# A change to a kernel

A Trainium2 kernel in raw Bass. Each change is traced through the code before it is run; then its result is given, and at the end why.

## The inputs

From the reference program:

~~~python
D_MODEL = 1024
BATCH = 1
SEQ = 256
DEPTH = 2
GRID_W = 64
CTX_LEN = 256
RMS_EPS = 1e-6
N_MOD = 9
D_FF = 2816
POOL_WINDOWS = (2, 4, 8, 16)
POOL_GROUPS = len(POOL_WINDOWS)
POOL_DIM = D_MODEL // 2
POOL_GROUP_DIM = POOL_DIM // POOL_GROUPS
MLA_HEADS = D_MODEL // 128
QK_NOPE_DIM = 64
QK_ROPE_DIM = 32
QK_HEAD_DIM = QK_NOPE_DIM + QK_ROPE_DIM
V_HEAD_DIM = 64
Q_LORA_RANK = 768
KV_LORA_RANK = 256
ROPE_AXIS_DIM = QK_ROPE_DIM // 2
ROPE_THETA = 10000.0
ATTN_SCALE = 1.0 / math.sqrt(QK_HEAD_DIM)
QBLOCK = 128
AB_IN_DIM = POOL_DIM + Q_LORA_RANK + KV_LORA_RANK + QK_ROPE_DIM
AB_OUT_DIM = POOL_DIM + MLA_HEADS * V_HEAD_DIM
CONV_DIM = D_MODEL
CONV_WIDTH = 3
N_EVEN = (DEPTH + 1) // 2
N_ODD = DEPTH // 2
kernel_name = 'hybrid_pool_mla_shortconv_dit_block'
_drawn_inputs = setup_inputs
def setup_inputs(seed: int = 0) -> dict:
    key = jax.random.key(seed)
    ks = jax.random.split(key, 24)
    def nrm(k, shape, scale):
        return jax.random.normal(k, shape, jnp.float32) * scale
    D, F = D_MODEL, D_FF
    return {
        'x': nrm(ks[0], (BATCH, SEQ, D), 1.0),
        'c': nrm(ks[1], (BATCH, D), 1.0),
        'ctx': nrm(ks[2], (BATCH, CTX_LEN, D), 1.0),
        'c_ctx': nrm(ks[3], (D,), 1.0),
        'norm_g': 1.0 + nrm(ks[4], (DEPTH, 3, D), 0.02),
        'w_mod': nrm(ks[5], (DEPTH, D, N_MOD * D), 0.5 * D ** -0.5),
        'b_mod': nrm(ks[6], (DEPTH, N_MOD * D), 0.02),
        'ffn_w_gate': nrm(ks[7], (DEPTH, 2, D, F), D ** -0.5),
        'ffn_w_up': nrm(ks[8], (DEPTH, 2, D, F), D ** -0.5),
        'ffn_w_down': nrm(ks[9], (DEPTH, 2, F, D), F ** -0.5),
        'ab_w_in': nrm(ks[10], (N_EVEN, D, AB_IN_DIM), D ** -0.5),
        'pool_w': nrm(ks[11], (N_EVEN, POOL_GROUPS, POOL_GROUP_DIM, POOL_GROUP_DIM), POOL_GROUP_DIM ** -0.5),
        'pool_scale': 1.0 + nrm(ks[12], (N_EVEN, POOL_DIM), 0.1),
        'q_norm_g': 1.0 + nrm(ks[13], (N_EVEN, Q_LORA_RANK), 0.02),
        'w_uq': nrm(ks[14], (N_EVEN, Q_LORA_RANK, MLA_HEADS * QK_HEAD_DIM), Q_LORA_RANK ** -0.5),
        'kv_norm_g': 1.0 + nrm(ks[15], (N_EVEN, KV_LORA_RANK), 0.02),
        'w_ukv': nrm(ks[16], (N_EVEN, KV_LORA_RANK, MLA_HEADS * (QK_NOPE_DIM + V_HEAD_DIM)), KV_LORA_RANK ** -0.5),
        'ab_w_out': nrm(ks[17], (N_EVEN, AB_OUT_DIM, D), AB_OUT_DIM ** -0.5),
        'conv_w_in': nrm(ks[18], (N_ODD, D, 3 * CONV_DIM), D ** -0.5),
        'conv_w': nrm(ks[19], (N_ODD, CONV_WIDTH, CONV_DIM), CONV_WIDTH ** -0.5),
        'conv_w_out': nrm(ks[20], (N_ODD, CONV_DIM, D), CONV_DIM ** -0.5),
        'final_norm_g': 1.0 + nrm(ks[21], (D,), 0.02),
    }
def setup_inputs(seed=0):
    import zlib
    import numpy as np
    out = dict(_drawn_inputs(seed))
    spreads = {}
    factors = {'ctx': 4.654,
     'norm_g': 3.898,
     'q_norm_g': 8.0,
     'w_uq': 2.669,
     'kv_norm_g': 8.0,
     'final_norm_g': 2.765}
    for name, (base, spread) in spreads.items():
        noise = np.random.default_rng([zlib.crc32(name.encode()), seed]).standard_normal(out[name].shape)
        drawn = base * np.exp(spread * noise) if base else spread * noise
        out[name] = __import__('jax').numpy.asarray(drawn.astype(out[name].dtype))
    for name, factor in factors.items():
        out[name] = (out[name] * factor).astype(out[name].dtype)
    return out
~~~

## The kernel

This version passes the check below. Parts that the changes do not touch are left out, as marked.

~~~python
import numpy as np
import concourse.bass as bass
from concourse import mybir
from contextlib import ExitStack
D, T, FF = 1024, 256, 2816
P = 128
KT = D // P
STEPS = FF // (2 * P)
BLOCK = 3
CH = 2048
RING = 3
MIX_CHUNKS, CONV_CHUNKS = 16, 16
HEADS, NOPE, ROPE, VD = 8, 64, 32, 64
QR, KVR = 768 // P, 256 // P
PAIRS = HEADS // 2
EPS = 1e-6
ATTN_SCALE = 1.0 / float(np.sqrt(NOPE + ROPE))
WINDOWS = (2, 4, 8, 16)
PAD = 8
PW = T + 2 * PAD
# ... lines 21 to 31 left out
MIX, CONV = 33, 115
# ... lines 33 to 48 left out
def build(nc, stream, w_mod, x_h, x_g, params, consts, inv_count, out):
    f32, f32r = mybir.dt.float32, mybir.dt.float32r
    ALU, ACT, AX = mybir.AluOpType, mybir.ActivationFunctionType, mybir.AxisListType
    ADD, SUB, MUL = ALU.add, ALU.subtract, ALU.mult
    place = [16512]
    def sb(name, shape, dt, at=None):
        size = 4 * int(np.prod(shape[1:]))
        if at is None:
            at = place[0]
            place[0] += (size + 31) // 32 * 32
        t = nc.alloc_sbuf_tensor_at(name, shape, dt, offset=at)
        where[name] = at
        return t
    where = {}
    raw = sb("raw", [P, RING, CH], f32)
# ... lines 64 to 71 stand in the diff
    silu = sb("silu", [P, 4 * T], f32)
    prod = sb("prod", [P, 4 * T], f32)
    mix_hi = sb("mix_hi", [P, KT, T], f32r)
    mix_lo = sb("mix_lo", [P, KT, T], f32r)
    kvn_hi = sb("kvn_hi", [P, KVR, 2 * T], f32r)
    kvn_lo = sb("kvn_lo", [P, KVR, 2 * T], f32r)
    region_q = sb("cq", [P, 10 * T], f32)
    region_kv = sb("ckv_region", [P, 8 * T], f32)
    std = sb("std", [P, T], f32)
    rstd = sb("rstd", [P, T], f32)
    par = sb("par", [P, N_PARAM], f32)
    con = sb("con", [P, P + 2 * T], f32)
    ones = sb("ones", [P, P], f32)
# ... lines 85 to 87 left out
    eps = sb("eps", [P, 1], f32)
# ... lines 89 to 98 left out
    cq = region_q[:, 0:QR * T].rearrange("p (k t) -> p k t", k=QR)
    q_f = sb("q_f", [P, 2 * T], f32, where["cq"])
    rope_a = sb("rope_a", [P, 2 * T], f32, where["cq"] + 8 * T)
    rope_b = sb("rope_b", [P, 2 * T], f32, where["cq"] + 16 * T)
    q_hi = sb("q_hi", [P, 2 * T], f32r, where["cq"] + 24 * T)
    q_lo = sb("q_lo", [P, 2 * T], f32r, where["cq"] + 32 * T)
    ckv = region_kv[:, 0:4 * T].rearrange("p (k t) -> p k t", k=KVR)
    ckv_sq = region_kv[:, 4 * T:8 * T].rearrange("p (k t) -> p k t", k=KVR)
    k_hi = sb("k_hi", [P, 2, 2 * T], f32r, where["ckv_region"])
    k_lo = sb("k_lo", [P, 2, 2 * T], f32r, where["ckv_region"] + 16 * T)
    context_sq = sb("context_sq", [P, KT, T], f32, where["mix_hi"])
    cq_sq = sb("cq_sq", [P, QR, T], f32, where["mix_hi"])
    inv_cnt = sb("inv_cnt", [P, 4, T], f32, where["mix_lo"])
    kv_std = sb("kv_std", [P, 2 * T], f32, where["scratch"])
    kv_rstd = sb("kv_rstd", [P, 2 * T], f32, where["scratch"] + 8 * T)
# ... lines 114 to 121 stand in the diff
    pt_lo = sb("pt_lo", [P, 2, 4, T], f32r, where["u_lo"] + 32 * T)
    pad_x = sb("pad_x", [P, 4, PW], f32, where["mod_raw"])
    win2 = sb("win2", [P, 4, PW], f32, where["mod_raw"] + 16 * PW)
    win4 = sb("win4", [P, 3, PW], f32, where["mod_raw"] + 32 * PW)
    win8 = sb("win8", [P, 2, PW], f32, where["mod_raw"] + 44 * PW)
    win16 = sb("win16", [P, 1, PW], f32, where["mod_raw"] + 52 * PW)
    start_row = sb("start_row", [2, 4, HALF], f32, where["silu"])
    p_hi = sb("p_hi", [P, 4, T], f32r, where["silu"])
    p_lo = sb("p_lo", [P, 4, T], f32r, where["silu"] + 16 * T)
    z_pad = sb("z_pad", [P, 2, T + 2], f32, where["scratch"])
    conv_1 = sb("conv_1", [P, 2, T], f32, where["scratch"] + 3072)
    conv_2 = sb("conv_2", [P, 2, T], f32, where["scratch"] + 5120)
    def col(name, k=0, n=1):
        return par[:, PARAM[name] + k:PARAM[name] + k + n]
# ... lines 136 to 144 left out
    with ctx:
        psum = ctx.enter_context(nc.psum_tensor("psum", [P, 8, 512], f32))
        F_GATE, F_UP, MODB, SSQ = 0, 2, 6, 7
# ... lines 148 to 154 left out
        multiplied = sem("multiplied")
# ... lines 156 to 177 left out
        pad_zeroed, pool_copied, pooled, p_hi_done, p_lo_done = (
            sem(n) for n in ("pad_zeroed", "pool_copied", "pooled", "p_hi_done", "p_lo_done"))
        kv_sq_done, kv_ssq_done, kv_std_done, kv_t_done, kv_hi_done, kv_lo_done = (
            sem(n) for n in ("kv_sq_done", "kv_ssq_done", "kv_std_done", "kv_t_done", "kv_hi_done", "kv_lo_done"))
        q_sq_done, q_ssq_done, q_std_done, q_t_done, qn_hi_done, qn_lo_done = (
            sem(n) for n in ("q_sq_done", "q_ssq_done", "q_std_done", "q_t_done", "qn_hi_done", "qn_lo_done"))
        kr_done, kr_hi_done, kr_lo_done = sem("kr_done"), sem("kr_hi_done"), sem("kr_lo_done")
        q_proj, k_proj, q_nope, q_roped, q_hi_done, q_lo_done = (
            sem(n) for n in ("q_proj", "k_proj", "q_nope", "q_roped", "q_hi_done", "q_lo_done"))
        k_hi_done, k_lo_done, v_hi_done, v_lo_done = (sem(n) for n in ("k_hi_done", "k_lo_done", "v_hi_done", "v_lo_done"))
        v_proj = sem("v_proj")
# ... lines 189 to 196 left out
        def turned_hi(act, r, a):
            for b in range(2):
                n = 4 * r + 2 * a + b
                act.wait_ge(p_turned, n + 1)
                act.activation(pt_hi[:, a, 2 * b:2 * b + 2, :],
                               psum[:, 4 + 2 * a + b, :].rearrange("p (k t) -> p k t", k=2), ACT.Copy).then_inc(pt_hi_done, 1)
        def turned_lo(dve, r, a):
            for b in range(2):
                n = 4 * r + 2 * a + b
                dve.wait_ge(pt_hi_done, n + 1)
                dve.tensor_tensor(pt_lo[:, a, 2 * b:2 * b + 2, :],
                                  psum[:, 4 + 2 * a + b, :].rearrange("p (k t) -> p k t", k=2),
                                  pt_hi[:, a, 2 * b:2 * b + 2, :].bitcast(f32), SUB).then_inc(pt_lo_done, 1)
        @block.sync
        def _(sp):
            def load(n, i=0):
                slot, uses = ring(n, i)
                if n >= RING:
                    sp.wait_ge(lo_ready[slot], uses - 1)
                sp.dma_start(raw[:, slot, :], stream[i * RING + n]).then_inc(raw_arrived[slot], 16)
# ... lines 217 to 223 left out
            sp.dma_start(resid[:, 0, :, :], x_h).then_inc(inputs_in, 16)
# ... lines 225 to 230 left out
            sp.dma_start(resid[:, 1, :, :], x_g).then_inc(context_in, 16)
# ... lines 232 to 238 left out
            sp.wait_ge(multiplied, MIX)
# ... lines 240 to 257 left out
        def _(act):
            def split_hi(n, i=0):
                slot, uses = ring(n, i)
                if n >= RING:
                    act.wait_ge(multiplied, i * RING + (n - RING + 1))
                act.wait_ge(raw_arrived[slot], uses * 16)
                act.activation(w_hi[:, slot, :], raw[:, slot, :], ACT.Copy).then_inc(hi_ready, 1)
            def fetch(func):
                act.activation(table[:, 0:1] if func == ACT.Silu else table[:, 1:2], eps[:, :], func)
# ... lines 267 to 270 left out
            def square_stream(e, between=None):
# ... lines 272 to 276 left out
                for j, (k, end) in enumerate(SQUARED):
                    if e >= 2:
                        act.wait_ge(taken, RESULT[e] - KT + end)
                    act.activation(scratch[:, k:end, :], resid[:, who, k:end, :], ACT.Square).then_inc(sq_done, 1)
                    if j == 1 and between is not None:
                        split_hi(between)
            def deviation(e):
                act.wait_ge(ssq_done, e + 1)
                if e > 0:
# ... lines 286 to 297 stand in the diff
                            act.wait_ge(context_in, 16)
                        act.activation(context_sq[:, k:end, :], resid[:, 1, k:end, :], ACT.Square).then_inc(sq_done, 1)
            def silu_gate(p):
                if p == 0:
                    act.activation(silu[:, :].rearrange("p (a t) -> p a t", a=2), psum[:, F_GATE:F_GATE + 2, :],
                                   ACT.Silu).then_inc(silu_done, 1)
                else:
                    act.activation(silu[:, 0:2 * T], psum[:, F_GATE, :], ACT.Silu).then_inc(silu_done, 1)
            def hidden_hi(p, step, i=0):
# ... lines 307 to 309 left out
                act.activation(hid_hi[:, at:at + 2, 0:width], prod[:, 0:2 * width].rearrange("p (a t) -> p a t", a=2),
                               ACT.Copy).then_inc(hid_hi_done, 1)
            def ffn_pass(p):
                first, ahead, positions = MOD[p]
                b = PASS[p] + 2
                with act.Fori(0, 3) as i:
# ... lines 316 to 322 left out
                    act.wait_ge(multiplied, i * 9 + (b + 1))
# ... lines 324 to 330 left out
                    act.wait_ge(multiplied, i * 9 + (b + 3))
# ... lines 332 to 344 left out
                    act.wait_ge(multiplied, i * 9 + (b + 8))
# ... lines 346 to 351 left out
                act.wait_ge(multiplied, b + 1)
# ... lines 353 to 362 left out
            def ffn_step0(p):
                act.wait_ge(multiplied, PASS[p] + 1)
# ... lines 365 to 371 left out
            def pool_copy(i):
                if i > 0:
                    act.wait_ge(multiplied, MIX + i + 1)
                act.activation(pad_x[:, 2 * i:2 * i + 2, PAD:PAD + T],
                               psum[:, 4 + i, :].rearrange("p (a t) -> p a t", a=2), ACT.Copy).then_inc(pool_copied, 1)
            def query_copy(i, chunk, bank):
                act.wait_ge(multiplied, chunk + 1)
                view = psum[:, bank, :].rearrange("p (a t) -> p a t", a=2)
                act.activation(cq[:, 2 * i:2 * i + 2, :], view, ACT.Copy).then_inc(act_step, 1)
                act.activation(cq_sq[:, 2 * i:2 * i + 2, :], view, ACT.Square).then_inc(q_sq_done, 1)
# ... lines 382 to 387 left out
            for half in range(START_HALVES):
                act.wait_ge(start_used, 2 * half + 2)
                act.activation(start_row[:, half, :], psum[0:2, half, :], ACT.Copy).then_inc(start_rows, 1)
                if 0 < half < 3:
                    split_hi(half - 1)
            modulated_hi(0)
            split_hi(2)
            deviation(1)
            fetch(ACT.Silu)
            modulated_hi(1)
# ... lines 398 to 400 left out
            deviation(2)
            split_hi(MIX + 1)
            modulated_hi(2)
            square_stream(3)
            split_hi(MIX + 2)
            act.wait_ge(multiplied, MIX + 1)
            act.wait_ge(pad_zeroed, 1)
# ... lines 408 to 424 stand in the diff
                           scale=1.0 / (KVR * P)).then_inc(kv_std_done, 1)
            split_hi(MIX + 8)
# ... lines 427 to 465 stand in the diff
                    for g in range(4):
                        act.activation(mix_hi[:, g, :], psum[:, 1 + g // 2, (g % 2) * T:(g % 2) * T + T], ACT.Identity,
                                       scale=col("pool_scale", g)).then_inc(pool_hi_done, 1)
                for a in range(2):
                    for qt in range(2):
                        n = 4 * r + 2 * a + qt
                        act.wait_ge(neg_max, n + 1)
                        if r > 0:
                            act.wait_ge(p_turned, 4 * (r - 1) + 2 * a + 2)
                        act.activation(probs[a][:, qt, :], psum[:, 4 + 2 * a + qt, :], ACT.Exp,
                                       bias=stat[:, 0, n:n + 1], scale=ATTN_SCALE,
                                       accum_out=stat[:, 1, n:n + 1]).then_inc(exp_done, 1)
                split_hi(MIX + 10 + r + r // (PAIRS - 1))
# ... lines 479 to 487 left out
                for a in range(2):
                    act.activation(mix_hi[a * VD:a * VD + VD, 4 + r, :], psum[a * VD:a * VD + VD, 3, a * T:a * T + T],
                                   ACT.Copy).then_inc(attn_hi_done, 1)
# ... lines 491 to 511 left out
            with act.Fori(0, KT // 2) as i:
                act.wait_ge(multiplied, i * RING + (CONV + 1))
                act.activation(silu[:, 0:2 * T], psum[:, GATE, :], ACT.Copy).then_inc(c_copied, 1)
# ... lines 515 to 518 left out
                act.activation(mix_hi[:, bass.ds(i * 2, 2), :], prod[:, 0:2 * T].rearrange("p (a t) -> p a t", a=2),
                               ACT.Copy).then_inc(conv_hi_done, 1)
# ... lines 521 to 532 left out
        def _(dve):
            steps = [0]
            def settle(ins):
                steps[0] += 1
                ins.then_inc(dve_step, 1)
                dve.wait_ge(dve_step, steps[0])
            def split_lo(n, i=0):
                slot, uses = ring(n, i)
                dve.wait_ge(hi_ready, i * RING + (n + 1))
                dve.tensor_tensor(w_lo[:, slot, :], raw[:, slot, :], w_hi[:, slot, :].bitcast(f32),
                                  SUB).then_inc(lo_ready[slot], 1)
            def add_squares(e, k):
                if k in (4, 5):
                    j = k - 3
                    dve.wait_ge(sq_done, len(SQUARED) * e + j + 1)
                    ins = dve.tensor_tensor(scratch[:, 0:2, :], scratch[:, 0:2, :], scratch[:, 2 * j:2 * j + 2, :], ADD)
# ... lines 549 to 552 left out
            def gather(which):
                first_chunk, norm = {"mix": (MIX + 12, (0, 1)), "conv": (CONV + 12, (1, 1))}[which]
                dve.wait_ge(taken, TAKEN[which])
                for k in range(KT):
                    if k % 2 == 0:
                        dve.wait_ge(multiplied, first_chunk + k // 2 + 1)
                    dve.scalar_tensor_tensor(resid[:, 0, k, :], psum[:, k // 2, k % 2 * T:k % 2 * T + T],
                                             shift(*norm, 0, k, 1, 2), resid[:, 0, k, :], MUL, ADD).then_inc(taken, 1)
# ... lines 561 to 563 left out
            def gather_down(p, k, i=0, last=False):
                if not last:
# ... lines 566 to 569 left out
                    else:
                        dve.wait_ge(multiplied, i * 9 + (PASS[p] + 9))
                else:
                    if k == 0:
                        dve.wait_ge(taken, TAKEN[p] + 3 * KT)
                    if k % 4 == 3:
                        dve.wait_ge(multiplied, PASS[p] + 32 + k // 4)
                    else:
                        dve.wait_ge(acc_ready, 27 * p + 21 + k - k // 4 + 1)
                for who in range(2 if p == 0 else 1):
                    ins = dve.scalar_tensor_tensor(resid[:, who, k, :], psum[:, DOWN[k], who * T:who * T + T],
                                                   shift(*KIND[p], who, k, 1, 2), resid[:, who, k, :], MUL, ADD)
                ins.then_inc(taken, 1)
            def inverse_rms(e):
                dve.wait_ge(std_done, e + 1)
                dve.reciprocal(rstd[:, :], std[:, :]).then_inc(rstd_done, 1)
            def modulate(e):
# ... lines 587 to 599 left out
                def scaled(j):
                    dve.scalar_tensor_tensor(scratch[:, j, :], resid[:, who, j, :], gain[:, j:j + 1],
                                             rstd[:, :], MUL, MUL).then_inc(t_done, 1)
                scaled(0)
                for j in range(KT):
# ... lines 605 to 610 left out
                    dve.scalar_tensor_tensor(u_lo[:, j, at], scratch[:, j, :], shift(*norm, who, j),
                                             u_hi[:, j, at].bitcast(f32), ADD, SUB).then_inc(u_lo_done, 1)
            def write_mod(half, i=0, per=1):
# ... lines 614 to 619 left out
                for c in range(conditions(half)):
                    last = dve.tensor_tensor(mod_out[:, bass.ds(i * (4 * per) + half * 4, 4), c], mod_sum[:, :, c],
# ... lines 622 to 624 left out
            def sum_mod(half, i=0, per=1):
                base, conds = mod_steps_before(half), conditions(half)
                for kt in range(KT):
# ... lines 628 to 630 left out
                    for c in range(conds):
# ... lines 632 to 635 left out
                        else:
                            dve.wait_ge(mod_step, i * (per * KT * conds) + (at - conds + 1))
                            ins = dve.scalar_tensor_tensor(mod_acc[:, c, :], w, cond[:, kt, c:c + 1],
                                                           mod_acc[:, c, :], MUL, ADD)
                        ins.then_inc(mod_step, 1)
            def hidden(p, step, i=0):
# ... lines 642 to 650 left out
                dve.scalar_tensor_tensor(tiles[1], tiles[0], 0.5, up, MUL, MUL).then_inc(prod_done, 1)
                dve.wait_ge(hid_hi_done, n)
                dve.tensor_tensor(hid_lo[:, at:at + 2, 0:width], tiles[1],
                                  hid_hi[:, at:at + 2, 0:width].bitcast(f32), SUB).then_inc(hid_lo_done, 1)
            def ffn_pass(p):
                first, ahead, positions = MOD[p]
                b = PASS[p] + 2
                with dve.Fori(0, 3) as i:
# ... lines 659 to 668 left out
                    dve.wait_ge(multiplied, i * 9 + (b + 2))
# ... lines 670 to 672 left out
                    dve.wait_ge(multiplied, i * 9 + (b + 4))
# ... lines 674 to 685 left out
                    dve.wait_ge(multiplied, i * 9 + (b + 9))
                    hidden(p, 3, i)
                    modulation(4)
                dve.wait_ge(multiplied, b + 29)
# ... lines 690 to 695 left out
            dve.memset(ones[:, :], 1.0).then_inc(consts_set, 1)
            dve.memset(eps[:, :], EPS).then_inc(consts_set, 1)
# ... lines 698 to 702 left out
            for c in range(2):
                last = dve.tensor_tensor(mod_out[:, 0:4 * START_HALVES, c],
                                         psum[:, MODB, 0:8 * START_HALVES].rearrange("p (k c) -> p k c", c=2)[:, :, c],
                                         col("b_mod", 0, 4 * START_HALVES), ADD)
# ... lines 707 to 710 left out
            settle(dve.tensor_tensor(context_sq[:, 0:4, :], context_sq[:, 0:4, :], context_sq[:, 4:8, :], ADD))
            dve.tensor_tensor(context_sq[:, 0:2, :], context_sq[:, 0:2, :], context_sq[:, 2:4, :], ADD).then_inc(sq_summed, 1)
            modulate(1)
            dve.wait_ge(cond_ready, 1)
            sum_mod(4)
            dve.wait_ge(multiplied, PASS[0] + 2)
            hidden(0, 0)
            ffn_pass(0)
# ... lines 719 to 763 stand in the diff
                                  ADD).then_inc(q_roped, 1)
# ... lines 765 to 772 stand in the diff
                    for g in range(4):
                        dve.scalar_tensor_tensor(mix_lo[:, g, :], psum[:, 1 + g // 2, (g % 2) * T:(g % 2) * T + T],
                                                 col("pool_scale", g), mix_hi[:, g, :].bitcast(f32), MUL,
                                                 SUB).then_inc(pool_lo_done, 1)
                for n in range(4 * r, 4 * r + 4):
                    dve.wait_ge(scored, n + 1)
                    settle(dve.reduce_max(stat[:, 2, n:n + 1], psum[:, 4 + n % 4, :], AX.X))
                    dve.tensor_scalar(stat[:, 0, n:n + 1], stat[:, 2, n:n + 1], -ATTN_SCALE, None,
                                      MUL).then_inc(neg_max, 1)
                for a in range(2):
                    for qt in range(2):
                        n = 4 * r + 2 * a + qt
                        dve.wait_ge(exp_done, n + 1)
                        settle(dve.reciprocal(stat[:, 3, n:n + 1], stat[:, 1, n:n + 1]))
                        dve.tensor_scalar(probs[a][:, qt, :], probs[a][:, qt, :], stat[:, 3, n:n + 1], None,
                                          MUL).then_inc(p_normal, 1)
# ... lines 789 to 795 left out
                for a in range(2):
                    rows = slice(a * VD, a * VD + VD)
                    last = dve.tensor_tensor(mix_lo[rows, 4 + r, :], psum[rows, 3, a * T:a * T + T],
# ... lines 799 to 802 left out
            for p in (1, 2):
                sum_mod(MOD[p][0])
                dve.wait_ge(multiplied, PASS[p] + 2)
# ... lines 806 to 812 left out
            with dve.Fori(0, KT // 2) as i:
                dve.wait_ge(c_copied, i + 1)
                dve.wait_ge(multiplied, i * RING + (CONV + 2))
                dve.tensor_tensor(z_pad[:, :, 1:1 + T], silu[:, 0:2 * T].rearrange("p (a t) -> p a t", a=2),
                                  psum[:, UP, :].rearrange("p (a t) -> p a t", a=2), MUL).then_inc(z_done, 1)
# ... lines 818 to 820 left out
                for a in range(2):
                    dve.tensor_scalar(conv_1[:, a, :], z_pad[:, a, 0:T], tap(a, 0), None, MUL).then_inc(tap_step, 1)
                for d, src, dst in ((1, conv_1, conv_2), (2, conv_2, conv_1)):
                    for a in range(2):
                        dve.wait_ge(tap_step, i * 6 + (2 * d - 1 + a))
                        dve.scalar_tensor_tensor(dst[:, a, :], z_pad[:, a, d:d + T], tap(a, d), src[:, a, :],
                                                 MUL, ADD).then_inc(tap_step, 1)
                dve.wait_ge(tap_step, i * 6 + 6)
                dve.wait_ge(multiplied, i * RING + (CONV + 3))
                dve.tensor_tensor(prod[:, 0:2 * T].rearrange("p (a t) -> p a t", a=2), conv_1[:, :, :],
                                  psum[:, 6, :].rearrange("p (a t) -> p a t", a=2), MUL).then_inc(conv_done, 1)
                dve.wait_ge(conv_hi_done, i + 1)
                at = bass.ds(i * 2, 2)
                dve.tensor_tensor(mix_lo[:, at, :], prod[:, 0:2 * T].rearrange("p (a t) -> p a t", a=2),
                                  mix_hi[:, at, :].bitcast(f32), SUB).then_inc(conv_lo_done, 1)
            gather("conv")
            modulate(7)
            dve.wait_ge(multiplied, PASS[3] + 2)
# ... lines 839 to 842 left out
        def _(pool):
            steps = [0]
            def settle(ins):
                steps[0] += 1
                ins.then_inc(pool_step, 1)
                pool.wait_ge(pool_step, steps[0])
            def split_lo(n, i=0):
                slot, uses = ring(n, i)
                pool.wait_ge(hi_ready, i * RING + (n + 1))
                pool.tensor_tensor(w_lo[:, slot, :], raw[:, slot, :], w_hi[:, slot, :].bitcast(f32),
                                   SUB).then_inc(lo_ready[slot], 1)
# ... lines 854 to 875 left out
            pool.wait_ge(pool_copied, 2)
# ... lines 877 to 882 left out
            for g, w in enumerate((win2[:, 0, :], win4[:, 0, :], win8[:, 0, :], win16[:, 0, :])):
                last = pool.tensor_tensor(win2[:, g, inner], w[:, inner], inv_cnt[:, g, :], MUL)
            settle(last)
            pool.tensor_tensor(win2[:, :, inner], win2[:, :, inner], pad_x[:, :, inner], SUB).then_inc(pooled, 1)
            for n in range(MIX + 7, MIX + 10):
                split_lo(n)
            pool.wait_ge(p_hi_done, 1)
            pool.tensor_tensor(p_lo[:, :, :], win2[:, :, inner], p_hi[:, :, :].bitcast(f32), SUB).then_inc(p_lo_done, 1)
# ... lines 891 to 905 left out
        def _(pe):
            def three(out, w_at, x_at, first, last, shared=False, start=None):
                begin = first if start is None else start
                pe.matmul(out, w_at[0], x_at[0], start=begin, stop=False, skip_group_check=shared)
                pe.matmul(out, w_at[0], x_at[1], start=False, stop=False, skip_group_check=shared)
                return pe.matmul(out, w_at[1], x_at[0], start=False, stop=last, skip_group_check=shared)
            def weights(slot, at):
                return w_hi[:, slot, at:at + P], w_lo[:, slot, at:at + P]
            def arrived(n, i=0):
                slot, uses = ring(n, i)
                pe.wait_ge(lo_ready[slot], uses)
                return slot
# ... lines 918 to 920 left out
            def project(n, bank, who, i=0, fresh=None):
                slot = arrived(n, i)
                if fresh is None:
                    for a in range(2):
                        for k in range(KT):
                            last = three(psum[:, bank, a * T:a * T + T], weights(slot, k * 256 + a * P),
                                         stream_in(k, who), k == 0, k == KT - 1)
                else:
                    for k in range(KT):
                        pe.wait_ge(u_lo_done, KT * fresh + k + 1)
                        for a in range(2):
                            last = three(psum[:, bank, a * T:a * T + T], weights(slot, k * 256 + a * P),
                                         stream_in(k, who), k == 0, k == KT - 1, True, k == 0 and a == 0)
                last.then_inc(multiplied, 1)
            def ffn_project(p, n, bank, i=0, fresh=None):
# ... lines 936 to 938 left out
                slot = arrived(n, i)
# ... lines 940 to 943 left out
                last.then_inc(multiplied, 1)
            def down(p, n, tiles, i=0, middle=None):
# ... lines 946 to 955 left out
                for c, uses in enumerate(order):
                    slot = arrived(n + c, i * 3)
# ... lines 958 to 978 left out
                    last.then_inc(multiplied, 1)
# ... lines 980 to 1045 left out
            for who in range(2):
                for c, bank in enumerate((F_GATE, F_UP)):
                    for k in range(KT):
                        if c == 0:
                            pe.wait_ge(u_lo_done, KT * who + k + 1)
                        for a in range(2):
                            last = three(psum[:, bank + a, who * T:who * T + T], weights(slots[c], k * 256 + a * P),
                                         stream_in(k, who), k == 0, k == KT - 1, True)
                        if (who, c, k) == (0, 1, 2):
                            sum_squares(1)
                    if who == 1:
                        last.then_inc(multiplied, 1)
            pe.wait_ge(std_done, 2)
            ffn_pass(0)
            sum_squares(2)
            project(MIX, 4, 0, fresh=2)
            project(MIX + 1, 5, 0)
# ... lines 1063 to 1100 stand in the diff
                    pe.wait_ge(attn_lo_done, r - 1)
                for t in range(4):
                    for k in range(KVR):
                        at = kv_at + k * 256
                        cols = [w[:, slot, at + 2 * NOPE:at + 2 * NOPE + 2 * VD] for w in (w_hi, w_lo)]
# ... lines 1106 to 1112 stand in the diff
                    pe.wait_ge(q_lo_done, r)
                for a in range(2):
                    for k in range(QR):
                        if r == 0 and a == 0:
# ... lines 1117 to 1123 stand in the diff
                if r == 0:
                    pe.wait_ge(kr_lo_done, 2)
                else:
                    pe.wait_ge(pt_lo_done, 4 * r)
                for a in range(2):
                    pe.wait_ge(k_lo_done, 2 * r + a + 1)
                    for qt in range(2):
                        at = slice(a * T + qt * P, a * T + qt * P + P)
                        last = three(psum[:, 4 + 2 * a + qt, :], (q_hi[rows, at], q_lo[rows, at]),
                                     (k_hi[rows, a, :], k_lo[rows, a, :]), True, True)
# ... lines 1134 to 1145 left out
            def attend_pair(r):
                pe.wait_ge(v_lo_done, min(r + 2, PAIRS))
                for a in range(2):
                    for kt in range(4):
                        pe.wait_ge(pt_lo_done, 4 * r + 2 * a + kt // 2 + 1)
                        last = three(psum[:, 3, a * T:a * T + T],
# ... lines 1152 to 1154 left out
            def project_out_chunk(base, i, tiles):
                slot = arrived(base + i)
                for k in tiles:
                    if base == MIX + 12 and i == 0 and k < 4:
                        pe.wait_ge(pool_lo_done, 4)
                    if base == MIX + 12 and k >= 4:
                        pe.wait_ge(attn_lo_done, k - 3)
                    if base == CONV + 12 and k % 2 == 0:
                        pe.wait_ge(conv_lo_done, k // 2 + 1)
                    for a in range(2):
                        last = three(psum[:, i, a * T:a * T + T], weights(slot, k * 256 + a * P),
# ... lines 1166 to 1173 stand in the diff
                    project_pair(r + 1)
                    turn_pair(r)
                    project_queries(r + 1)
                    attend_pair(r)
                    if r + 2 == PAIRS:
                        slot = arrived(MIX + 11)
                        pe.wait_ge(p_lo_done, 1)
                        pe.wait_ge(k_lo_done, 2 * PAIRS)
                        for g in range(4):
                            last = three(psum[:, 1 + g // 2, (g % 2) * T:(g % 2) * T + T], weights(slot, g * P),
                                         (p_hi[:, g, :], p_lo[:, g, :]), True, True)
                        last.then_inc(multiplied, 1)
# ... lines 1186 to 1218 left out
def _ffn_chunks(gate, up, down):
    gate, up, down = _tiles(gate), _tiles(up), _tiles(down)
    chunks = []
    for block in range(0, STEPS, BLOCK):
        last = min(block + BLOCK, STEPS)
# ... lines 1224 to 1228 left out
def _column_chunks(w):
    w = _tiles(w)
    return [np.ascontiguousarray(w[:, :, c:c + 256]).reshape(P, CH) for c in range(0, w.shape[2], 256)]
def _padded(w):
    w = w.reshape(P, -1)
    return np.concatenate([w, np.zeros((P, CH - w.shape[1]), w.dtype)], axis=1)
def _swap(w):
    return np.concatenate([w[..., 8:16], w[..., 0:8], w[..., 24:32], w[..., 16:24]], axis=-1)
def kernel(**inputs):
# ... lines 1238 to 1241 left out
    pool_in, cq_in, ckv_in, kr_in = w_in[:, 0:512], w_in[:, 512:1280], w_in[:, 1280:1536], w_in[:, 1536:1568]
    kr = _tiles(np.concatenate([np.zeros((D, NOPE), w_in.dtype), kr_in, _swap(kr_in)], axis=1))
    w_uq = a["w_uq"][0].reshape(QR * P, HEADS, NOPE + ROPE)
    w_uq = np.concatenate([w_uq, _swap(w_uq[:, :, NOPE:])], axis=2)
    w_ukv = a["w_ukv"][0].reshape(KVR * P, HEADS, NOPE + VD)
    heads = []
    for r in range(PAIRS):
        q = _tiles(w_uq[:, 2 * r:2 * r + 2].reshape(QR * P, 256)).reshape(P, QR * 256)
        pair = w_ukv[:, 2 * r:2 * r + 2]
        pair = np.stack([pair[:, :, :NOPE], pair[:, :, NOPE:]], axis=1)
        kv = _tiles(pair.reshape(KVR * P, 256)).reshape(P, KVR * 256)
        heads.append(np.concatenate([q, kv], axis=1))
# ... lines 1254 to 1260 stand in the diff
    for i in range(4):
        chunks += [b_c_val[1][i], b_c_val[2][i], b_c_val[0][i]]
    chunks += _column_chunks(a["conv_w_out"][0])
    chunks += _ffn_chunks(a["ffn_w_gate"][1, 1], a["ffn_w_up"][1, 1], a["ffn_w_down"][1, 1])
    stream = np.stack(chunks)
    w_mod = a["w_mod"].reshape(LAYERS, 2, 4, P, HALVES, HALF).transpose(0, 4, 1, 3, 2, 5)
    w_mod = np.ascontiguousarray(w_mod).reshape(LAYERS * HALVES * 2, P, 4, HALF)
# ... lines 1268 to 1299 left out
~~~

## The check

Each version is built for the chip and then run in the instruction-level simulator with its race detector on. The run must end, and the outputs must be finite and agree with the reference within bounds. A version can fail by a data race, a semaphore race, a deadlock, NaN or inf, wrong values, a read of memory that it has not written, or a refusal by the build. The simulator fills memory that was never written with NaN and refuses most reads of bytes that still belong to an earlier tile.

## Change 1, to the kernel above

~~~diff
--- before.py
+++ after.py
@@ -64,8 +64,8 @@
     w_hi = sb("w_hi", [P, RING, CH], f32r)
     w_lo = sb("w_lo", [P, RING, CH], f32r)
     mod_raw = sb("mod_raw", [P, 2, 4, HALF], f32)
+    resid = sb("resid", [P, 2, KT, T], f32)
     mod_acc = sb("mod_acc", [P, 2, HALF], f32)
-    resid = sb("resid", [P, 2, KT, T], f32)
     u_hi = sb("u_hi", [P, KT, 2 * T], f32r)
     u_lo = sb("u_lo", [P, KT, 2 * T], f32r)
     scratch = sb("scratch", [P, KT, T], f32)
@@ -114,8 +114,8 @@
     kr_f = sb("kr_f", [P, 2 * T], f32, where["scratch"] + 16 * T)
     v_hi = sb("v_hi", [P, 2, 2 * T], f32r, where["scratch"])
     v_lo = sb("v_lo", [P, 2, 2 * T], f32r, where["scratch"] + 16 * T)
-    qn_hi = sb("qn_hi", [P, QR, T], f32r, where["u_hi"])
-    qn_lo = sb("qn_lo", [P, QR, T], f32r, where["u_hi"] + 4 * QR * T)
+    qn_hi = sb("qn_hi", [P, QR, T], f32r, where["resid"] + 4 * KT * T)
+    qn_lo = sb("qn_lo", [P, QR, T], f32r, where["resid"] + 4 * KT * T + 4 * QR * T)
     probs = [sb("probs0", [P, 2, 2 * T], f32, where["u_hi"] + 8 * QR * T),
              sb("probs1", [P, 2, 2 * T], f32, where["mod_raw"] + 32 * PW)]
     pt_hi = sb("pt_hi", [P, 2, 4, T], f32r, where["u_lo"])
@@ -286,12 +286,14 @@
                     act.wait_ge(rstd_done, e)
                 act.activation(std[:, :], psum[:, SSQ, 0:T], ACT.Sqrt, bias=eps[:, :],
                                scale=1.0 / D).then_inc(std_done, 1)
-            def modulated_hi(e):
+            def modulated_hi(e, between=None):
                 who, norm = JOINS[e]
                 for j in range(KT):
                     act.wait_ge(t_done, KT * e + j + 1)
                     act.activation(u_hi[:, j, who * T:who * T + T], scratch[:, j, :], ACT.Identity,
                                    bias=shift(*norm, who, j)).then_inc(u_hi_done, 1)
+                    if j == 3 and between is not None:
+                        split_hi(between)
                     if e == 0 and 2 <= j < 7:
                         k, end = SQUARED[j - 2]
                         if k == 0:
@@ -408,17 +410,24 @@
             pool_copy(0)
             split_hi(MIX + 3)
             deviation(3)
+            split_hi(MIX + 4)
             pool_copy(1)
-            modulated_hi(3)
-            split_hi(MIX + 4)
-            for i in range(2):
-                query_copy(i, MIX + 2 + i, 2 + i)
-                split_hi(MIX + 5 + i)
-            act.wait_ge(multiplied, MIX + 5)
+            modulated_hi(3, MIX + 5)
+            query_copy(0, MIX + 2, 2)
+            query_copy(1, MIX + 3, 3)
+            split_hi(MIX + 6)
+            query_copy(2, MIX + 4, 4)
+            act.wait_ge(q_ssq_done, 1)
+            act.activation(std[:, :], psum[:, SSQ, 0:T], ACT.Sqrt, bias=eps[:, :],
+                           scale=1.0 / (QR * P)).then_inc(q_std_done, 1)
+            act.wait_ge(multiplied, MIX + 6)
             for i, bank in enumerate((6, 0)):
                 act.activation(ckv[:, i, :], psum[:, bank, :], ACT.Copy).then_inc(act_step, 1)
                 act.activation(ckv_sq[:, i, :], psum[:, bank, :], ACT.Square).then_inc(kv_sq_done, 1)
             split_hi(MIX + 7)
+            for i in range(QR):
+                act.wait_ge(q_t_done, i + 1)
+                act.activation(qn_hi[:, i, :], cq_sq[:, i, :], ACT.Copy).then_inc(qn_hi_done, 1)
             act.wait_ge(kv_ssq_done, 1)
             act.wait_ge(u_lo_done, 4 * KT)
             act.activation(kv_std[:, :], psum[:, 5, :], ACT.Sqrt, bias=eps[:, :],
@@ -427,39 +436,38 @@
             for i in range(KVR):
                 act.wait_ge(kv_t_done, i + 1)
                 act.activation(kvn_hi[:, i, :], ckv_sq[:, i, :], ACT.Copy).then_inc(kv_hi_done, 1)
-            query_copy(2, MIX + 6, 4)
-            act.wait_ge(q_ssq_done, 1)
-            act.activation(std[:, :], psum[:, 6, 0:T], ACT.Sqrt, bias=eps[:, :],
-                           scale=1.0 / (QR * P)).then_inc(q_std_done, 1)
+            fetch(ACT.Exp)
             act.wait_ge(kr_done, 1)
             act.wait_ge(kv_lo_done, KVR)
             for a in range(2):
                 act.activation(k_hi[NOPE:NOPE + ROPE, a, :], kr_f[NOPE:NOPE + ROPE, :],
                                ACT.Copy).then_inc(kr_hi_done, 1)
-            for i in range(QR):
-                act.wait_ge(q_t_done, i + 1)
-                act.activation(qn_hi[:, i, :], cq_sq[:, i, :], ACT.Copy).then_inc(qn_hi_done, 1)
-            split_hi(MIX + 9)
-            act.wait_ge(pooled, 1)
-            act.activation(p_hi[:, :, :], win2[:, :, PAD:PAD + T], ACT.Copy).then_inc(p_hi_done, 1)
-            fetch(ACT.Exp)
             def projected_hi(r):
                 for a in range(2):
                     act.wait_ge(k_proj, r + 1)
-                    act.activation(k_hi[0:NOPE, a, :], psum[a * NOPE:a * NOPE + NOPE, 1, :], ACT.Copy).then_inc(k_hi_done, 1)
-                act.wait_ge(v_proj, r + 1)
+                    act.activation(k_hi[0:NOPE, a, :], psum[a * NOPE:a * NOPE + NOPE, 2, :], ACT.Copy).then_inc(k_hi_done, 1)
+                if r == 0:
+                    act.wait_ge(multiplied, MIX + 8)
+                else:
+                    act.wait_ge(v_proj, r)
                 act.wait_ge(kr_lo_done, 2)
                 act.activation(v_hi[:, r % 2, :], psum[:, 3, :], ACT.Copy).then_inc(v_hi_done, 1)
             def queries_hi(r):
-                act.wait_ge(multiplied, MIX + 8 + r)
+                if r == 0:
+                    act.wait_ge(q_proj, 1)
+                else:
+                    act.wait_ge(multiplied, MIX + 8 + r)
                 if r > 0:
                     act.wait_ge(q_lo_done, r)
                 act.activation(q_f[0:NOPE, :], psum[0:NOPE, 0, :], ACT.Copy).then_inc(q_nope, 1)
                 act.wait_ge(q_nope, r + 1)
                 act.wait_ge(q_roped, r + 1)
                 act.activation(q_hi[0:NOPE + ROPE, :], q_f[0:NOPE + ROPE, :], ACT.Copy).then_inc(q_hi_done, 1)
+            queries_hi(0)
             projected_hi(0)
-            queries_hi(0)
+            act.wait_ge(pooled, 1)
+            act.activation(p_hi[:, :, :], win2[:, :, PAD:PAD + T], ACT.Copy).then_inc(p_hi_done, 1)
+            split_hi(MIX + 9)
             for r in range(PAIRS):
                 if r + 1 == PAIRS:
                     act.wait_ge(multiplied, MIX + 12)
@@ -719,45 +727,48 @@
             modulate(2)
             modulate(3)
             dve.wait_ge(u_lo_done, 4 * KT)
+            dve.wait_ge(q_std_done, 1)
+            settle(dve.reciprocal(rstd[:, :], std[:, :]))
+            for i in range(QR):
+                dve.scalar_tensor_tensor(cq_sq[:, i, :], cq[:, i, :], col("q_norm_g", i), rstd[:, :],
+                                         MUL, MUL).then_inc(q_t_done, 1)
+            for i in range(QR):
+                dve.wait_ge(qn_hi_done, i + 1)
+                dve.tensor_tensor(qn_lo[:, i, :], cq_sq[:, i, :], qn_hi[:, i, :].bitcast(f32),
+                                  SUB).then_inc(qn_lo_done, 1)
             dve.wait_ge(kv_std_done, 1)
             settle(dve.reciprocal(kv_rstd[:, :], kv_std[:, :]))
             for i in range(KVR):
                 dve.scalar_tensor_tensor(ckv_sq[:, i, :], ckv[:, i, :], col("kv_norm_g", i), kv_rstd[:, :],
                                          MUL, MUL).then_inc(kv_t_done, 1)
-            dve.wait_ge(multiplied, MIX + 6)
+            for i in range(KVR):
+                dve.wait_ge(kv_hi_done, i + 1)
+                dve.tensor_tensor(kvn_lo[:, i, :], ckv_sq[:, i, :], kvn_hi[:, i, :].bitcast(f32),
+                                  SUB).then_inc(kv_lo_done, 1)
+            dve.wait_ge(multiplied, MIX + 7)
             rope_rows, swap_rows = slice(NOPE, NOPE + ROPE), slice(NOPE + ROPE, P)
             kr_a, kr_b = prod[rope_rows, 0:T], prod[rope_rows, T:2 * T]
             dve.tensor_tensor(kr_a, psum[rope_rows, 1, 0:T], con[rope_rows, P:P + T], MUL)
             settle(dve.tensor_tensor(kr_b, psum[swap_rows, 1, 0:T], con[swap_rows, P:P + T], MUL))
             dve.tensor_tensor(kr_f[rope_rows, 0:T], kr_a, kr_b, ADD)
             dve.tensor_copy(kr_f[rope_rows, T:2 * T], psum[rope_rows, 1, T:2 * T]).then_inc(kr_done, 1)
-            for i in range(KVR):
-                dve.wait_ge(kv_hi_done, i + 1)
-                dve.tensor_tensor(kvn_lo[:, i, :], ckv_sq[:, i, :], kvn_hi[:, i, :].bitcast(f32),
-                                  SUB).then_inc(kv_lo_done, 1)
-            dve.wait_ge(q_std_done, 1)
-            settle(dve.reciprocal(rstd[:, :], std[:, :]))
-            for i in range(QR):
-                dve.scalar_tensor_tensor(cq_sq[:, i, :], cq[:, i, :], col("q_norm_g", i), rstd[:, :],
-                                         MUL, MUL).then_inc(q_t_done, 1)
             for a in range(2):
                 dve.wait_ge(kr_hi_done, a + 1)
                 dve.tensor_tensor(k_lo[rope_rows, a, :], kr_f[rope_rows, :], k_hi[rope_rows, a, :].bitcast(f32),
                                   SUB).then_inc(kr_lo_done, 1)
-            for i in range(QR):
-                dve.wait_ge(qn_hi_done, i + 1)
-                dve.tensor_tensor(qn_lo[:, i, :], cq_sq[:, i, :], qn_hi[:, i, :].bitcast(f32),
-                                  SUB).then_inc(qn_lo_done, 1)
             def projected_lo(r):
                 for a in range(2):
                     dve.wait_ge(k_hi_done, 2 * r + 2)
-                    dve.tensor_tensor(k_lo[0:NOPE, a, :], psum[a * NOPE:a * NOPE + NOPE, 1, :], k_hi[0:NOPE, a, :].bitcast(f32),
+                    dve.tensor_tensor(k_lo[0:NOPE, a, :], psum[a * NOPE:a * NOPE + NOPE, 2, :], k_hi[0:NOPE, a, :].bitcast(f32),
                                       SUB).then_inc(k_lo_done, 1)
                 dve.wait_ge(v_hi_done, r + 1)
                 dve.tensor_tensor(v_lo[:, r % 2, :], psum[:, 3, :], v_hi[:, r % 2, :].bitcast(f32),
                                   SUB).then_inc(v_lo_done, 1)
             def queries_lo(r):
-                dve.wait_ge(multiplied, MIX + 8 + r)
+                if r == 0:
+                    dve.wait_ge(q_proj, 1)
+                else:
+                    dve.wait_ge(multiplied, MIX + 8 + r)
                 dve.tensor_tensor(rope_a[rope_rows, :], psum[rope_rows, 0, :], con[rope_rows, P:P + 2 * T], MUL)
                 settle(dve.tensor_tensor(rope_b[rope_rows, :], psum[swap_rows, 0, :], con[swap_rows, P:P + 2 * T], MUL))
                 dve.tensor_tensor(q_f[rope_rows, :], rope_a[rope_rows, :], rope_b[rope_rows, :],
@@ -765,8 +776,8 @@
                 dve.wait_ge(q_hi_done, r + 1)
                 dve.tensor_tensor(q_lo[0:NOPE + ROPE, :], q_f[0:NOPE + ROPE, :], q_hi[0:NOPE + ROPE, :].bitcast(f32),
                                   SUB).then_inc(q_lo_done, 1)
+            queries_lo(0)
             projected_lo(0)
-            queries_lo(0)
             for r in range(PAIRS):
                 if r + 1 == PAIRS:
                     dve.wait_ge(pool_hi_done, 4)
@@ -1063,38 +1074,40 @@
             sum_squares(3)
             project(MIX + 2, 2, 0)
             project(MIX + 3, 3, 0)
+            pe.wait_ge(pool_copied, 1)
+            project(MIX + 4, 4, 0)
             pe.wait_ge(u_lo_done, 4 * KT)
-            slot = arrived(MIX + 4)
+            slot = arrived(MIX + 5)
             for a, bank in enumerate((6, 0)):
                 for k in range(KT):
                     last = three(psum[:, bank, :], weights(slot, k * 256 + a * P), stream_in(k, 0, 2 * T),
                                  k == 0, k == KT - 1)
+                if a == 0:
+                    for i in range(QR):
+                        if i % 2 == 0:
+                            pe.wait_ge(q_sq_done, i // 2 + 1)
+                        q_last = pe.matmul(psum[:, SSQ, 0:T], ones[:, :], cq_sq[:, i, :], start=i == 0, stop=i == QR - 1)
+                    q_last.then_inc(q_ssq_done, 1)
             last.then_inc(multiplied, 1)
-            slot = arrived(MIX + 5)
+            slot = arrived(MIX + 6)
             for k in range(KT):
                 last = three(psum[:, 1, :], weights(slot, k * P), stream_in(k, 0, 2 * T), k == 0, k == KT - 1)
+                if k == KT // 2:
+                    pe.wait_ge(pool_copied, 2)
+                    pe.wait_ge(kv_sq_done, 2)
+                    for i in range(KVR):
+                        kv_last = pe.matmul(psum[:, 5, :], ones[:, :], ckv_sq[:, i, :], start=i == 0, stop=i == KVR - 1)
+                    kv_last.then_inc(kv_ssq_done, 1)
             last.then_inc(multiplied, 1)
-            pe.wait_ge(pool_copied, 2)
-            pe.wait_ge(kv_sq_done, 2)
-            for i in range(KVR):
-                last = pe.matmul(psum[:, 5, :], ones[:, :], ckv_sq[:, i, :], start=i == 0, stop=i == KVR - 1)
-            last.then_inc(kv_ssq_done, 1)
-            project(MIX + 6, 4, 0)
-            for i in range(QR):
-                if i % 2 == 0:
-                    pe.wait_ge(q_sq_done, i // 2 + 1)
-                last = pe.matmul(psum[:, 6, 0:T], ones[:, :], cq_sq[:, i, :], start=i == 0, stop=i == QR - 1)
-            last.then_inc(q_ssq_done, 1)
             def project_pair(r):
                 slot = arrived(MIX + 7 + r)
                 kv_at = QR * 256
                 if r == 0:
-                    pe.wait_ge(kr_done, 1)
                     pe.wait_ge(kv_lo_done, KVR)
                 else:
                     pe.wait_ge(k_lo_done, 2 * r)
                 for k in range(KVR):
-                    last = three(psum[:, 1, :], weights(slot, kv_at + k * 256), (kvn_hi[:, k, :], kvn_lo[:, k, :]),
+                    last = three(psum[:, 2, :], weights(slot, kv_at + k * 256), (kvn_hi[:, k, :], kvn_lo[:, k, :]),
                                  k == 0, k == KVR - 1)
                 last.then_inc(k_proj, 1)
                 if r > 1:
@@ -1106,7 +1119,7 @@
                         rows = [w[:, k, t * P:t * P + P] for w in (kvn_hi, kvn_lo)]
                         last = three(psum[:, 3, t * P:t * P + P], rows, cols,
                                      k == 0, k == KVR - 1)
-                last.then_inc(v_proj, 1)
+                last.then_inc(multiplied if r == 0 else v_proj, 1)
             def project_queries(r):
                 slot = arrived(MIX + 7 + r)
                 if r > 0:
@@ -1117,7 +1130,7 @@
                             pe.wait_ge(qn_lo_done, k + 1)
                         last = three(psum[:, 0, a * T:a * T + T], weights(slot, k * 256 + a * P),
                                      (qn_hi[:, k, :], qn_lo[:, k, :]), k == 0, k == QR - 1)
-                last.then_inc(multiplied, 1)
+                last.then_inc(q_proj if r == 0 else multiplied, 1)
             def score_pair(r):
                 rows = slice(0, NOPE + ROPE)
                 pe.wait_ge(q_lo_done, r + 1)
@@ -1166,8 +1179,8 @@
                                      (mix_hi[:, k, :], mix_lo[:, k, :]), k == 0, k == KT - 1, True, k == 0 and a == 0)
                 if tiles[-1] == KT - 1:
                     last.then_inc(multiplied, 1)
+            project_queries(0)
             project_pair(0)
-            project_queries(0)
             score_pair(0)
             for r in range(PAIRS):
                 if r + 1 < PAIRS:
@@ -1254,7 +1267,7 @@
     b_c_val = [_column_chunks(a["conv_w_in"][0][:, D * m:D * m + D]) for m in range(3)]
     chunks = _ffn_chunks(a["ffn_w_gate"][0, 0], a["ffn_w_up"][0, 0], a["ffn_w_down"][0, 0])
     cq_chunks = _column_chunks(cq_in)
-    chunks += _column_chunks(pool_in) + cq_chunks[:2] + _column_chunks(ckv_in) + [_padded(kr)] + cq_chunks[2:] + heads
+    chunks += _column_chunks(pool_in) + cq_chunks + _column_chunks(ckv_in) + [_padded(kr)] + heads
     chunks += [_padded(a["pool_w"][0].transpose(1, 0, 2))] + _column_chunks(a["ab_w_out"][0])
     chunks += _ffn_chunks(a["ffn_w_gate"][0, 1], a["ffn_w_up"][0, 1], a["ffn_w_down"][0, 1])
     chunks += _ffn_chunks(a["ffn_w_gate"][1, 0], a["ffn_w_up"][1, 0], a["ffn_w_down"][1, 0])
~~~

### Trace

1. Hunks in order.
- `resid` is allocated before `mod_acc`.
- `qn_hi` and `qn_lo` move from `u_hi` to `resid` + 4·KT·T.
- `modulated_hi` gains `between`, a `split_hi` at j = 3.
- ACT: the third query chunk and `q_std` run before the kv chain, and `qn_hi` before `kv_std`. `projected_hi` reads bank 2 and changes a wait; `queries_hi(0)` waits `q_proj` and precedes `projected_hi(0)`; `p_hi` and `split_hi(MIX + 9)` come last.
- DVE: the q norm comes first, `kvn_lo` before `kr`, `k_lo` from bank 2, and `queries_lo(0)` before `projected_lo(0)`.
- PE: the third query chunk is MIX+4, ckv MIX+5 (q sum of squares inside, bank 7), kr MIX+6 (kv sum inside, bank 5). K goes to bank 2; `multiplied`, `v_proj` and `q_proj` swap roles; queries(0) precede pair(0).
- Host: the `cq_chunks` become contiguous.

2. Chunk order. Pool has 512/256 = 2 chunks (MIX, +1), cq 3 (+2..+4), ckv +5, kr +6, heads +7..+10, and pool_w +11. `arrived(MIX + 5)` for ckv and `arrived(MIX + 6)` for kr match the host.

3. `multiplied`. After the third query chunk it is MIX+5, after ckv MIX+6, after kr MIX+7. `project_queries(0)` gives `q_proj` = 1 and `project_pair(0)` gives MIX+8. Queries(1) give MIX+9, queries(3) MIX+11. DVE waits MIX+7 for kr; ACT waits MIX+8 before v(0). `v_proj` reaches 1 at pair 1, where ACT waits `v_proj` ≥ r = 1. Slot reuse: `split_hi(MIX + 10)` waits MIX+8, raised by the last user of chunk MIX+7. All counts match.

4. Bytes. `qn_hi` is 6·256·4 = 6144 and starts 8192 into `resid`; `qn_lo` ends 20480 in. `resid` is 16384 long, so 4096 bytes fall on `mod_acc`. Nine thousand two hundred sixteen modulation columns in units of four 128-tiles give HALF = 512, so `mod_acc` is 2·512·4 = 4096. Nothing beyond it is touched.
Who still needs those bytes? `resid[:, 1]` is last read by `modulate(3)` on DVE and by ACT's `square_stream(3)`. ACT writes `qn_hi` only after `q_t_done`, which follows `modulate(3)`. `gather("mix")` touches only `resid[:, 0]`. The next `sum_mod` follows attention. The readers of `mod_acc` in pass 0 are in left-out lines.

5. Does moving `qn` matter for `u_hi`? PE still reads `u_hi` for kr, and `qn` no longer lives there, so no conflict arises. `probs0` at `u_hi` + 12288 is written only after scores, behind kr on PE.

6. Could ACT's `split_hi(MIX + 5)` inside `modulated_hi(3)` deadlock? It waits `multiplied` ≥ MIX+3, that is `project(MIX + 2, 2, 0)`. PE reaches that after `sum_squares(3)`, which `deviation(3)` had already consumed. `split_hi(MIX + 4)` needs MIX+2 and `split_hi(MIX + 6)` needs MIX+4; both precede anything waiting on `u_lo_done` 4·KT. `query_copy(2)` waits MIX+5, raised before that wait too. PE's q sum waits `q_sq_done` 1, 2, 3, and all three copies precede ACT's `q_ssq_done` wait. No cycle is visible, although part of the GpSimd order is left out.

7. Bank 7 and `std`. The q sum overwrites bank 7 after PE's `u_lo_done` 4·KT wait, which follows `std_done` 4 through DVE. The new `std` write follows `q_ssq_done`, hence DVE's reciprocal for event 3. Both are ordered.

8. Interleaved groups. The kv sum uses bank 5 inside the bank 1 group. The Trainium skill's PSUM page limits a clearing matmul's zero region to its own bank, so bank 1's partial sum survives. `pool_copied` 2 protects bank 5.

9. Banks 0, 1, 2, 4. Queries(0) overwrite bank 0 after `qn_lo_done`, which follows `qn_hi`, after ACT's ckv copies. Bank 4 waits `pool_copied` 1. K(0) in bank 2 follows `q_sq_done` 1. Dropping the `kr_done` wait is harmless, since K no longer writes bank 1. The pool output to banks 1 and 2 waits `k_lo_done` 2·PAIRS.

10. Aliases. `q_f` over `cq` is written after `q_proj`, which follows all `q_t`. `k_hi` over `ckv` waits `kv_lo_done` KVR. `v_hi` over `kv_std` waits `kr_lo_done` 2. `p_lo` over `prod` follows `p_hi_done`, which follows `kr_done`. `p_hi` before `split_hi(MIX + 9)` suits GpSimd: its split of MIX+9 needs only that later `split_hi`, and `p_lo` comes after.

11. Bank 3 across pair 0 and pair 1. V(0) lands in `psum[:, 3, ...]`. Its readers are ACT's `v_hi` and DVE's `v_lo` in `projected_lo(0)`. The next writer is `project_pair(1)`. What holds it back? Its waits are `arrived(MIX + 8)`, `k_lo_done` ≥ 2, and `if r > 1: pe.wait_ge(attn_lo_done, r - 1)`, which is skipped at r = 1.

12. The earlier calls on PE: `score_pair(0)` waits `q_lo_done` ≥ 1, `kr_lo_done` ≥ 2 and `k_lo_done` ≥ 1, then 2. Before the change, DVE ran `projected_lo(0)` and then `queries_lo(0)`, so `q_lo_done` = 1 came after `v_lo(0)` on DVE's in-order queue, and that wait ordered bank 3. Now DVE runs `queries_lo(0)` first, raising `q_lo_done` before `projected_lo(0)`. There the order is k_lo a=0, k_lo a=1, then `dve.wait_ge(v_hi_done, r + 1)`, then `v_lo`. The value `k_lo_done` = 2 precedes `v_lo`, and `k_hi_done` = 2 on ACT precedes `v_hi`.

13. Does `arrived(MIX + 8)` imply V was read? `split_hi(MIX + 8)` sits before the `kvn_hi` copies on ACT, and GpSimd's split 8 follows `pooled` and split 7. It does not imply it. The first `v_lo_done` wait is in `attend_pair(0)`, after `project_pair(1)` has written bank 3. Lines 1134 to 1145 are left out; the printed waits give no order. In time, PE has 12 score matmuls and 6 K matmuls in between, so values would probably survive, but no semaphore orders the write against the two reads.

14. For r = 2, `attn_lo_done` ≥ 1 follows attend(0), which waited `v_lo_done` 2, so bank 3 is ordered there. The hole is pair 1 only.

15. Weighing. Counts, aliases and chunk order hold. The one fault met is PE's V(1) write to bank 3, unordered with ACT's `v_hi(0)` and DVE's `v_lo(0)` reads. A race detector working from semaphore order should report it; a left-out wait would hide it. The forecast is a data race on PSUM bank 3.

Verdict before the run: it fails with a data race (chance of passing: 17 in 100).

### Result

The version failed with a data race.

~~~text
PsumBankConflict: PSUM bank conflict (core 0): PE WRITE(psum) and the earlier Activation READ(psum) both use PSUM bank 3, partitions 0-31, and nothing orders them: the earlier instruction is Activation instruction #187 and engine PE is only synchronized with Activation instructions through #186.
Prior Instruction I-692 : ACT Activation wait:S[kr_lo_done]>=2 out=[dt.float32r@v_hi_100_set:[[1024, 128], [1, 512]]] in=[dt.float32@psum_set+1536:[[4096, 128], [1, 512]], 0, 1, 0] func=ActivationFunctionType.Copy  update:S[v_hi_done]++1
Current Instruction I-5223 :  PE Matmult out=[dt.float32@psum_set+1536:[[4096, 128], [1, 128]]] in=[dt.float32r@w_hi_50_set+5760:[[6144, 128], [1, 128]], dt.float32r@kvn_hi_62_set:[[1024, 128], [1, 128]]] start_tensor_calc=True stop_tensor_calc=False tile_size=(128, 128) tile_position=(0, 0) 
~~~

## Trying a fix

Steps 11 to 13 found this. I-692, Activation #187, is the `v_hi` read of bank 3; #186 is likely `k_hi` a = 1, as far as `k_lo_done` 2 reaches; I-5223 is PE's V(1) write. PE needs `v_lo_done` 1, which covers both readers.

~~~diff
--- before.py
+++ after.py
@@ -1111,4 +1111,6 @@
                                  k == 0, k == KVR - 1)
                 last.then_inc(k_proj, 1)
+                if r == 1:
+                    pe.wait_ge(v_lo_done, 1)
                 if r > 1:
                     pe.wait_ge(attn_lo_done, r - 1)
~~~

`v_lo(0)` waits `v_hi_done` 1, so `v_lo_done` 1 orders both reads of bank 3 before V(1). No cycle arises: ACT's `v_hi(0)` needs only `multiplied` MIX + 8, raised by V(0), and `kr_lo_done` 2. The second increment of `v_lo_done` comes after V(1). Later pairs keep `attn_lo_done`. The remaining risk is a fault hidden behind this one, in `mod_acc`, the chunk ring or left-out lines. Chance of passing: 82 in 100.

The patched version passed the check.

The run confirms that the added wait closes the reported conflict and that no second fault shows in the simulator; the patched version was not run on a chip. The patch cures the fault. It sits after `k_proj`, so K(1) keeps its freedom, and the one overlap given up is V(1) with the two bank 3 reads, which was the fault itself. That #186 is the `k_hi` copy stays likely, not shown.

## Why change 1 failed

Two engines may touch one PSUM bank and quadrant only with an order between them. The message supplies that rule. The Trainium skill's PSUM page makes it real: a TensorE write meeting a ScalarE read there raises a collision and can corrupt the read. A chip would be exposed when the write overlaps a read; were the write to land first, the read would take V(1) in place of V(0). Neither was run on a chip. Before the change, `score_pair(0)`'s wait on `q_lo_done` covered `v_lo(0)`, because DVE ran `projected_lo(0)` first.

The trace in hindsight. Steps 11 to 14 decided it and hold. The DVE read of bank 3, which step 15 names as well, is not reported, but the same new wait orders it.

The patched version keeps the new aliases, chunk order and `multiplied` counts, and it passed. For the simulator that settles the doubts in steps 4 and 6 that touched left-out lines. Step 13's "values would probably survive" was a guess, and no run shows it.

To carry over. When two calls on one engine are swapped, list every buffer and PSUM bank where a read or write of the formerly first call was ordered only by a semaphore that the formerly second call raises. Then check the first loop trips that a guard such as `if r > 1` leaves without their own wait.
